# Widening the MoE expert-weight staging ring from six to twelve slots by reusing SBUF of finished phases

A Trainium2 kernel in raw Bass, reviewed for correctness before it was run.

## The reference

~~~python
import math
import jax, jax.numpy as jnp
from jax import lax
import numpy as np
D_MODEL = 1024
BATCH = 1
SEQ = 512
DEPTH = 1
CHUNK = 64
MEM_LEN = 256
HEAD_DIM = 64
SB_HEADS = 8
SB_WIDTH = SB_HEADS * HEAD_DIM
POOL_WINDOWS = (2, 4, 8, 16)
POOL_GROUPS = 4
POOL_GROUP_DIM = 64
POOL_WIDTH = POOL_GROUPS * POOL_GROUP_DIM
X_HEADS = 4
X_WIDTH = X_HEADS * HEAD_DIM
N_BRANCH = 3
IN_COLS = 3 * SB_WIDTH + POOL_WIDTH + X_WIDTH + N_BRANCH * D_MODEL
Q_BLOCK = 128
N_GROUPS = 4
EXPERTS_PER_GROUP = 4
N_EXPERTS = N_GROUPS * EXPERTS_PER_GROUP
TOP_K = 2
EXPERT_FF = 512
EPS = 1e-6
kernel_name = "stickbreak_pool_memxattn_hiermoe_trunk"
def rmsnorm(x, g):
    xf = x.astype(jnp.float32)
    y = xf * lax.rsqrt(jnp.mean(xf * xf, axis=-1, keepdims=True) + EPS)
    return (y * g.astype(jnp.float32)).astype(x.dtype)
def stick_breaking_attention(q, k, v):
    B, H, S, Dh = q.shape
    nb = S // Q_BLOCK
    scale = Dh ** -0.5
    qb = q.reshape(B, H, nb, Q_BLOCK, Dh).transpose(2, 0, 1, 3, 4)
    key_pos = jnp.arange(S)
    def block(args):
        qi, i = args
        z = jnp.einsum('bhqd,bhkd->bhqk', qi, k).astype(jnp.float32) * scale
        q_pos = i * Q_BLOCK + jnp.arange(Q_BLOCK)
        strict = key_pos[None, :] < q_pos[:, None]
        log_1m = jnp.where(strict, jax.nn.log_sigmoid(-z), 0.0)
        tail = lax.cumsum(log_1m, axis=3, reverse=True) - log_1m
        a = jnp.where(strict, jnp.exp(jax.nn.log_sigmoid(z) + tail), 0.0)
        return jnp.einsum('bhqk,bhkd->bhqd', a.astype(v.dtype), v)
    out = lax.map(block, (qb, jnp.arange(nb)))
    return out.transpose(1, 2, 0, 3, 4).reshape(B, H, S, Dh)
def multiscale_pool(u, w_pool, pool_scale):
    B, S, _ = u.shape
    ug = u.reshape(B, S, POOL_GROUPS, POOL_GROUP_DIM)
    pos = jnp.arange(1, S + 1, dtype=jnp.float32)
    outs = []
    for g, w in enumerate(POOL_WINDOWS):
        ch = ug[:, :, g].astype(jnp.float32)
        c = jnp.cumsum(ch, axis=1)
        c_lag = jnp.pad(c, ((0, 0), (w, 0), (0, 0)))[:, :S]
        mean = (c - c_lag) / jnp.minimum(pos, w)[None, :, None]
        outs.append(mean - ch)
    d = jnp.stack(outs, axis=2).astype(u.dtype)
    y = jnp.einsum('bsgc,gcd->bsgd', d, w_pool)
    return y.reshape(B, S, POOL_WIDTH) * pool_scale
def memory_cross_attention(qx, mem_n, w_kv_mem):
    B, S, _ = qx.shape
    M = mem_n.shape[1]
    q = qx.reshape(B, S, X_HEADS, HEAD_DIM)
    kv = mem_n @ w_kv_mem
    k = kv[..., :X_WIDTH].reshape(B, M, X_HEADS, HEAD_DIM)
    v = kv[..., X_WIDTH:].reshape(B, M, X_HEADS, HEAD_DIM)
    s = jnp.einsum('bqhd,bmhd->bhqm', q, k).astype(jnp.float32) * (HEAD_DIM ** -0.5)
    p = jax.nn.softmax(s, axis=-1).astype(v.dtype)
    o = jnp.einsum('bhqm,bmhd->bqhd', p, v)
    return o.reshape(B, S, X_WIDTH)
def hybrid_mixer(h, mem_n, w_in, w_pool, pool_scale, w_kv_mem, w_up_sb, w_up_pool, w_up_x, w_out):
    B, S, _ = h.shape
    z = h @ w_in
    o = 0
    q = z[..., o:o + SB_WIDTH]; o += SB_WIDTH
    k = z[..., o:o + SB_WIDTH]; o += SB_WIDTH
    v = z[..., o:o + SB_WIDTH]; o += SB_WIDTH
    u = z[..., o:o + POOL_WIDTH]; o += POOL_WIDTH
    qx = z[..., o:o + X_WIDTH]; o += X_WIDTH
    g = z[..., o:o + N_BRANCH * D_MODEL]
    def heads(t):
        return t.reshape(B, S, SB_HEADS, HEAD_DIM).transpose(0, 2, 1, 3)
    sb = stick_breaking_attention(heads(q), heads(k), heads(v))
    sb = sb.transpose(0, 2, 1, 3).reshape(B, S, SB_WIDTH)
    pl = multiscale_pool(u, w_pool, pool_scale)
    xa = memory_cross_attention(qx, mem_n, w_kv_mem)
    gates = jax.nn.sigmoid(g.astype(jnp.float32)).astype(h.dtype).reshape(B, S, N_BRANCH, D_MODEL)
    merged = (gates[:, :, 0] * (sb @ w_up_sb)
              + gates[:, :, 1] * (pl @ w_up_pool)
              + gates[:, :, 2] * (xa @ w_up_x))
    return merged @ w_out
def hierarchical_moe(h, w_group, b_group, w_router, b_router, w_gate, w_up, w_down):
    B, S, D = h.shape
    t = h.reshape(-1, D)
    T = t.shape[0]
    gl = (t @ w_group).astype(jnp.float32) + b_group.astype(jnp.float32)
    gp = jax.nn.softmax(gl, axis=-1)
    g_idx = jnp.argmax(gl, axis=-1)
    g_prob = jnp.take_along_axis(gp, g_idx[:, None], axis=1)[:, 0]
    el = ((t @ w_router).astype(jnp.float32) + b_router.astype(jnp.float32)).reshape(T, N_GROUPS, EXPERTS_PER_GROUP)
    el_sel = jnp.take_along_axis(el, g_idx[:, None, None], axis=1)[:, 0]
    top_v, top_i = lax.top_k(el_sel, TOP_K)
    wts = jax.nn.softmax(top_v, axis=-1) * g_prob[:, None]
    e_idx = g_idx[:, None] * EXPERTS_PER_GROUP + top_i
    gate = jnp.sum(jax.nn.one_hot(e_idx, N_EXPERTS, dtype=jnp.float32) * wts[..., None], axis=1)
    gate = gate.astype(t.dtype)
    out = jnp.zeros_like(t)
    for e in range(N_EXPERTS):
        a = jax.nn.silu(t @ w_gate[e]) * (t @ w_up[e])
        out = out + gate[:, e:e + 1] * (a @ w_down[e])
    return out.reshape(B, S, D)
def setup_inputs(seed: int = 0) -> dict:
    key = jax.random.key(seed)
    ks = jax.random.split(key, 24)
    f = jnp.float32
    L, D = DEPTH, D_MODEL
    def nrm(k, shape, fan_in):
        return jax.random.normal(k, shape, f) * (fan_in ** -0.5)
    def gain(k, shape):
        return 1.0 + 0.02 * jax.random.normal(k, shape, f)
    return {
        "x": jax.random.normal(ks[0], (BATCH, SEQ, D), f),
        "mem": jax.random.normal(ks[1], (BATCH, MEM_LEN, D), f),
        "norm_mix": gain(ks[2], (L, D)),
        "norm_mem": gain(ks[3], (L, D)),
        "w_in": nrm(ks[4], (L, D, IN_COLS), D),
        "w_pool": nrm(ks[5], (L, POOL_GROUPS, POOL_GROUP_DIM, POOL_GROUP_DIM), POOL_GROUP_DIM),
        "pool_scale": gain(ks[6], (L, POOL_WIDTH)),
        "w_kv_mem": nrm(ks[7], (L, D, 2 * X_WIDTH), D),
        "w_up_sb": nrm(ks[8], (L, SB_WIDTH, D), SB_WIDTH),
        "w_up_pool": nrm(ks[9], (L, POOL_WIDTH, D), POOL_WIDTH),
        "w_up_x": nrm(ks[10], (L, X_WIDTH, D), X_WIDTH),
        "w_out": nrm(ks[11], (L, D, D), D),
        "norm_ffn": gain(ks[12], (L, D)),
        "w_group": nrm(ks[13], (L, D, N_GROUPS), D),
        "b_group": 0.01 * jax.random.normal(ks[14], (L, N_GROUPS), f),
        "w_router": nrm(ks[15], (L, D, N_EXPERTS), D),
        "b_router": 0.01 * jax.random.normal(ks[16], (L, N_EXPERTS), f),
        "w_gate": nrm(ks[17], (L, N_EXPERTS, D, EXPERT_FF), D),
        "w_up": nrm(ks[18], (L, N_EXPERTS, D, EXPERT_FF), D),
        "w_down": nrm(ks[19], (L, N_EXPERTS, EXPERT_FF, D), EXPERT_FF),
        "norm_final": gain(ks[20], (D,)),
    }
def reference(x, mem, norm_mix, norm_mem, w_in, w_pool, pool_scale, w_kv_mem, w_up_sb, w_up_pool,
              w_up_x, w_out, norm_ffn, w_group, b_group, w_router, b_router, w_gate, w_up, w_down,
              norm_final):
    for l in range(DEPTH):
        h = rmsnorm(x, norm_mix[l])
        mem_n = rmsnorm(mem, norm_mem[l])
        x = x + hybrid_mixer(h, mem_n, w_in[l], w_pool[l], pool_scale[l], w_kv_mem[l],
                             w_up_sb[l], w_up_pool[l], w_up_x[l], w_out[l])
        h = rmsnorm(x, norm_ffn[l])
        x = x + hierarchical_moe(h, w_group[l], b_group[l], w_router[l], b_router[l],
                                 w_gate[l], w_up[l], w_down[l])
    return rmsnorm(x, norm_final)
_drawn_inputs = setup_inputs
def setup_inputs(seed=0):
    import zlib
    import numpy as np
    out = dict(_drawn_inputs(seed))
    spreads = {}
    factors = {'norm_mix': 2.848,
     'norm_mem': 8.0,
     'pool_scale': 11.289,
     'b_group': 35.248,
     'b_router': 52.688,
     'norm_final': 8.689,
     'norm_ffn': 8.0}
    for name, (base, spread) in spreads.items():
        noise = np.random.default_rng([zlib.crc32(name.encode()), seed]).standard_normal(out[name].shape)
        drawn = base * np.exp(spread * noise) if base else spread * noise
        out[name] = __import__('jax').numpy.asarray(drawn.astype(out[name].dtype))
    for name, factor in factors.items():
        out[name] = (out[name] * factor).astype(out[name].dtype)
    return out
~~~

## The kernel before

This version passed the check below.

Parts that the change does not touch are left out, as marked.

~~~python
from contextlib import ExitStack
import concourse.bass as bass
from concourse import mybir
F32 = mybir.dt.float32
F32R = mybir.dt.float32r
BF16 = mybir.dt.bfloat16
I32 = mybir.dt.int32
U32 = mybir.dt.uint32
ALU = mybir.AluOpType
ACT = mybir.ActivationFunctionType
AX_X = mybir.AxisListType.X
P = 128
EPS = 1e-6
BIG = 1e30
NEG = -float(2 ** 100)
D = 1024
S = 512
MEM = 256
DH = 64
HEADS = 8
XHEADS = 4
SBW = 512
PW = 256
XW = 256
NG, EPG, NE, FF = 4, 4, 16, 512
KD = D // P
TB = S // P
MB = MEM // P
COL_K, COL_V, COL_U, COL_QX, COL_G = 512, 1024, 1536, 1792, 2048
SCALE = DH ** -0.5
OVER = (2 * S - 1) // P
TILES = NE + OVER
SLOT_TILES = TILES + 1
NO_ROW = 4 * S
CW = 2048
SPLIT = 3
RAW = 3
RAW_MOE = 6
FULL = 64
C_KM, C_VM, C_QX, C_U, C_V, C_PAIR = 0, 1, 2, 3, 4, 6
C_MERGE = C_PAIR + HEADS // 2
PER_DP = 6
C_OUT = C_MERGE + PER_DP * (KD // 2)
C_MOE = C_OUT + 4
PER_E = 6
C_OVER = C_MOE + PER_E * NE
assert C_MOE % 2 == 0 and PER_DP % SPLIT == 0 and PER_E % SPLIT == 0
ZOFF = {0: 0, 1: 512, 3: 896, 2: 1024}
ZN = {sb: S - P * sb for sb in range(TB)}
ZW = 1280
def stage_map(base):
    at = {}
    o = base
    for name, size in (("const", 9216), ("ring_hi", 4 * CW * SPLIT), ("ring_lo", 4 * CW * SPLIT),
                       ("raw", 4 * CW * RAW), ("m", 98304), ("t", 30720)):
        at[name] = o
        o += size
    at["end"] = o
    return at
def build_trunk(nc, x, mem, norm_mix, norm_mem, w_in, w_pool, pool_scale, w_kv_mem, w_up_sb,
                w_up_pool, w_up_x, w_out, norm_ffn, w_group, b_group, w_router, b_router,
                w_gate, w_up, w_down, norm_final, out):
    base = (nc.sbuf_base + 63) // 64 * 64
    at = stage_map(base)
    assert at["end"] <= nc.sbuf_usable_end, at
    cursor = {}
    def sb(name, shape, dt, region, offset=None):
        size = 1
        for n in shape[1:]:
# ... lines 70 to 75 left out
    KB = 1024
# ... lines 77 to 163 left out
    sig = sb("sig", [P, 3, 2, S], F32, "t", 0)
    merged = sb("merged", [P, 2, S], F32, "t", 12 * KB)
    branch = sb("branch", [P, 2, S], F32, "t", 16 * KB)
    gffn_bc = sb("gffn_bc", [P, D], F32, "t", 24 * KB)
    x2 = sb("x2", [P, TB, D], F32, "m", 0)
    h2 = sb("h2", [P, TB, D], F32, "m", 16 * KB)
    h2T = sb("h2T", [P, TB, KD, P], F32, "t", 0)
    rt = [sb(f"rt{i}", [P, TB, NE], F32, "t", 16 * KB + 256 * i) for i in range(16)]
    onehot_b = sb("onehot_b", [P, TB, NE], BF16, "t", 20 * KB)
    cmp_t = sb("cmp_t", [P, OVER, NE], F32, "t", 21 * KB)
    picked = sb("picked", [P, 2, TB, NE], F32, "t", 22 * KB)
    picked_slot = sb("picked_slot", [P, 2, TB, NE], F32, "t", 22 * KB + 512)
    at_part = sb("at_part", [P, 2 * TB, P], F32, "m", 80 * KB)
    at_tile = sb("at_tile", [P, 2 * TB, SLOT_TILES], F32, "m", 84 * KB)
    ex_before = sb("ex_before", [P, NE, NE], F32, "m", 85 * KB)
    raw_b = sb("raw_b", [P, RAW_MOE - RAW, CW], F32, "m", 32 * KB)
    xe = sb("xe", [P, D], F32, "m", 56 * KB)
    xT_hi = sb("xT_hi", [P, D], F32R, "m", 60 * KB)
    xT_lo = sb("xT_lo", [P, D], F32R, "m", 64 * KB)
    silu_g = sb("silu_g", [P, FF], F32, "m", 68 * KB)
    act_e = sb("act_e", [P, FF], F32, "m", 70 * KB)
    aT_hi = sb("aT_hi", [P, FF], F32R, "m", 72 * KB)
    aT_lo = sb("aT_lo", [P, FF], F32R, "m", 74 * KB)
    ye = sb("ye", [P, D], F32, "m", 76 * KB)
    y_in = sb("y_in", [P, TB, 2, D], F32, "m", 16 * KB)
    junk2 = sb("junk2", [P, D], F32, "m", 88 * KB)
    gfin_bc = sb("gfin_bc", [P, D], F32, "m", 92 * KB)
    ps = nc.alloc_psum_tensor("ps", [P, 8 * 512], F32)
    def bank(b, n=1):
        return ps[:, 512 * b:512 * (b + n)]
    h2_rows = nc.dram_tensor("h2_rows", [S, D], F32, kind="Internal").ap()
    y_rows = nc.dram_tensor("y_rows", [2 * S, D], F32, kind="Internal").ap()
    ctx = ExitStack()
    with ctx:
        sems = {}
        def sem(name):
            sems[name] = ctx.enter_context(nc.semaphore(name))
            return sems[name]
        consts_ready = sem("consts_ready")
        consts_mem = sem("consts_mem")
        gain_in = sem("gain_in")
        mem_in = sem("mem_in")
        sp_free = sem("sp_free")
        x_in = [sem(f"x_in{t}") for t in range(TB)]
        small_in = sem("small_in")
        raw_full = [sem(f"raw_full{s}") for s in range(RAW_MOE)]
        hi_ready = sem("hi_ready")
        lo_ready = sem("lo_ready")
        chunk_used = sem("chunk_used")
        act_c = sem("act_c")
# ... lines 214 to 294 left out
        at_ps = sem("at_ps")
        at_h = sem("at_h")
        at_l = sem("at_l")
        y_a = sem("y_a")
        y_v = sem("y_v")
        y_out = sem("y_out")
        y_back = [sem(f"y_back{t}") for t in range(TB)]
        comb_ready = sem("comb_ready")
        res_ready = sem("res_ready")
        out_done = sem("out_done")
        block = ctx.enter_context(nc.Block())
        def raw_slot(c):
            c0 = c[0]
            if c0 < C_MOE:
                return raw_a[:, c0 % RAW, :], raw_full[c0 % RAW]
            s = (c0 - C_MOE) % RAW_MOE
            return (raw_a[:, s, :] if s < RAW else raw_b[:, s - RAW, :]), raw_full[s]
        def raw_count(c):
            c0, i, per = c
            if c0 < C_MOE:
                n = c0 // RAW + 1
                return FULL * n if i is None else FULL * n + i * (FULL * (per // RAW))
            m = c0 - C_MOE
            s = m % RAW_MOE
            before = len(range(s, C_MOE, RAW)) if s < RAW else 0
            n = before + m // RAW_MOE + 1
            return FULL * n if i is None else FULL * n + i * (FULL * (per // RAW_MOE))
        def upto(c, less=0):
            c0, i, per = c
            n = c0 + 1 - less
            return n if i is None else n + i * per
        def split_hi(act, c, width=CW):
            buf, full = raw_slot(c)
            act.wait_ge(full, raw_count(c))
            if c[0] >= SPLIT or c[1] is not None:
                act.wait_ge(chunk_used, upto(c, SPLIT))
            act.activation(ring_hi[:, c[0] % SPLIT, 0:width], buf[:, 0:width], ACT.Copy).then_inc(hi_ready, 1)
        def split_lo(dve, c, width=CW):
            buf, _ = raw_slot(c)
            s = c[0] % SPLIT
            dve.wait_ge(hi_ready, upto(c))
            dve.tensor_tensor(ring_lo[:, s, 0:width], buf[:, 0:width],
                              ring_hi[:, s, 0:width].bitcast(F32), ALU.subtract).then_inc(lo_ready, 1)
        def K(c0, i=None, per=0):
            return (c0, i, per)
        def after(eng, c):
            eng.wait_ge(chunk_used, upto(c))
        def width_of(c0):
            if C_MERGE <= c0 < C_OUT:
                return (CW, CW, CW, CW // 2, CW // 4, CW // 4)[(c0 - C_MERGE) % PER_DP]
# ... lines 345 to 350 left out
        def _(sp):
# ... lines 352 to 355 left out
            def load(c, pieces):
                buf, full = raw_slot(c)
                for (a, b, shape), src in pieces:
                    dst = buf[:, a:b].rearrange("p (k n) -> p k n", k=shape)
                    sp.dma_start(dst, src).then_inc(full, FULL // len(pieces))
            def rows(w, k0, k1, c0, c1):
                return w[k0 * P:k1 * P, c0:c1].rearrange("(k p) n -> p k n", p=P)
            win = w_in[0]
# ... lines 364 to 369 left out
            for i, c0 in ((C_U, COL_U),):
                sp.wait_ge(lo_ready, i - RAW + 1)
                load(K(i), [((0, CW, KD), rows(win, 0, KD, c0, c0 + 256))])
            for kh in range(2):
                sp.wait_ge(lo_ready, C_V + kh - RAW + 1)
                load(K(C_V + kh), [((0, CW, 4), rows(win, 4 * kh, 4 * kh + 4, COL_V, COL_V + SBW))])
            for pr in range(HEADS // 2):
                sp.wait_ge(lo_ready, C_PAIR + pr - RAW + 1)
                load(K(C_PAIR + pr), [((0, 1024, KD), rows(win, 0, KD, pr * P, pr * P + P)),
                                      ((1024, 2048, KD), rows(win, 0, KD, COL_K + pr * P, COL_K + pr * P + P))])
            with sp.Fori(0, KD // 2) as dp:
                branch_col = sp.snap(dp * 256)
                for g in range(3):
                    c = K(C_MERGE + g, dp, PER_DP)
                    sp.wait_ge(lo_ready, upto(c, RAW))
                    col = COL_G + g * D
                    load(c, [((0, CW, KD), win[:, bass.ds(dp * 256 + col, 256)].rearrange("(k p) n -> p k n", p=P))])
                for j, (w, kk) in enumerate(((w_up_sb, 4), (w_up_pool, 2), (w_up_x, 2))):
                    c = K(C_MERGE + 3 + j, dp, PER_DP)
                    sp.wait_ge(lo_ready, upto(c, RAW))
                    sp.sem_inc(sp_free, 1)
                    load(c, [((0, kk * 256, kk), w[0][:, bass.ds(branch_col, 256)].rearrange("(k p) n -> p k n", p=P))])
            for i in range(4):
                half, kh = divmod(i, 2)
                sp.wait_ge(lo_ready, C_OUT + i - RAW + 1)
                load(K(C_OUT + i), [((0, CW, 4), rows(w_out[0], 4 * kh, 4 * kh + 4, half * 512, half * 512 + 512))])
            def expert_in(c, i, e):
                k0 = 2 * i * P
                load(c, [((0, CW // 2, 2), w_gate[0, e, k0:k0 + 2 * P, :].rearrange("(k p) n -> p k n", p=P)),
                         ((CW // 2, CW, 2), w_up[0, e, k0:k0 + 2 * P, :].rearrange("(k p) n -> p k n", p=P))])
            def expert_out(c, i, e):
                k0 = 2 * i * P
                load(c, [((0, CW, 2), w_down[0, e, k0:k0 + 2 * P, :].rearrange("(k p) n -> p k n", p=P))])
            for i in range(4):
                s = i % RAW_MOE
                if s < RAW:
                    last = max(c for c in range(C_MOE) if c % RAW == s)
                    sp.wait_ge(lo_ready, last + 1)
                else:
                    after(sp, K(C_OUT + 3))
                expert_in(K(C_MOE + i), i, 0)
            for i in range(2):
                c = K(C_MOE + 4 + i)
                after(sp, K(C_OUT + 3))
                expert_in(c, i, 1)
            for i in range(2, 4):
                c = K(C_MOE + 4 + i)
                sp.wait_ge(lo_ready, upto(c, RAW_MOE))
                expert_in(c, i, 1)
            for i in range(2):
                c = K(C_MOE + 8 + i)
                sp.wait_ge(lo_ready, upto(c, RAW_MOE))
                expert_out(c, i, 0)
            with sp.Fori(0, NE - 2) as j:
                for i in range(4):
                    c = K(C_MOE + 10 + i, j, PER_E)
                    sp.wait_ge(lo_ready, upto(c, RAW_MOE))
                    expert_in(c, i, j + 2)
                for i in range(2):
                    c = K(C_MOE + 14 + i, j, PER_E)
                    sp.wait_ge(lo_ready, upto(c, RAW_MOE))
                    expert_out(c, i, j + 1)
            for i in range(2):
                c = K(C_OVER - 2 + i)
                sp.wait_ge(lo_ready, upto(c, RAW_MOE))
                expert_out(c, i, NE - 1)
            sp.wait_ge(route_ready, 1)
            n_over = sp.value_load(tab[0:1, 0:1], min_val=0, max_val=OVER)
            with sp.Fori(0, OVER) as j:
                with sp.If(n_over > j):
                    e = sp.value_load(tab[0:1, bass.ds(j + 1, 1)], min_val=0, max_val=NE - 1)
                    for i in range(4):
                        c = K(C_OVER + i, j, PER_E)
                        sp.wait_ge(lo_ready, upto(c, RAW_MOE))
                        expert_in(c, i, e)
                    for i in range(2):
                        c = K(C_OVER + 4 + i, j, PER_E)
                        sp.wait_ge(lo_ready, upto(c, RAW_MOE))
                        expert_out(c, i, e)
                sp.nop()
            for t in range(TB):
                sp.wait_ge(res_ready, t + 1)
                sp.dma_start(out[0, t * P:(t + 1) * P, :], x2[:, t, :]).then_inc(out_done, 16)
            sp.wait_ge(out_done, 16 * TB)
        @block.gpsimd
        def _(pool):
            n_step = [0]
            def step(ins):
                n_step[0] += 1
                ins.then_inc(consts_mem, 1)
                pool.wait_ge(consts_mem, n_step[0])
            step(pool.memset(eps_c[:, :], EPS))
            step(pool.memset(ident[:, :], 0.0))
            step(pool.affine_select(out=ident[:, :], in_=ident[:, :], compare_op=ALU.not_equal, fill=1.0,
                                    base=0, pattern=[[-1, P]], channel_multiplier=1))
            step(pool.memset(tri_f[:, :], 0.0))
            step(pool.affine_select(out=tri_f[:, :], in_=tri_f[:, :], compare_op=ALU.is_gt, fill=-1.0,
                                    base=0, pattern=[[1, P]], channel_multiplier=-1))
            step(pool.memset(negmask[:, :], 0.0))
            step(pool.affine_select(out=negmask[:, :], in_=negmask[:, :], compare_op=ALU.is_gt, fill=NEG,
                                    base=0, pattern=[[1, P]], channel_multiplier=-1))
# ... lines 471 to 473 left out
            step(pool.memset(ones_b[:, :], 1.0))
            step(pool.iota(pos[:, :], pattern=[[1, 16]], base=1, channel_multiplier=0,
                           allow_small_or_imprecise_dtypes=True))
            step(pool.iota(jm[:, :], pattern=[[1, NE]], base=-64, channel_multiplier=0,
                           allow_small_or_imprecise_dtypes=True))
            step(pool.iota(e128[:, :], pattern=[[P, NE]], base=0, channel_multiplier=0,
                           allow_small_or_imprecise_dtypes=True))
            step(pool.memset(wp[:, :, :], 0.0))
            step(pool.iota(slot_no[:, :], pattern=[[1, P]], base=0, channel_multiplier=0))
            step(pool.iota(tile_no[:, :], pattern=[[1, SLOT_TILES]], base=0, channel_multiplier=0))
            step(pool.iota(pair_id[:, :], pattern=[[1, 2], [2 * P, TB]], base=-NO_ROW, channel_multiplier=2,
                           allow_small_or_imprecise_dtypes=True))
            pool.sem_inc(consts_ready, 1)
            for g in range(4):
                lo = DH * (g % 2)
                pool.dma_start(wp[lo:lo + DH, g // 2, lo:lo + DH], w_pool[0, g]).then_inc(small_in, 16)
            pool.dma_start(wr[:, :, 0:NG], w_group[0].rearrange("(k p) n -> p k n", p=P)).then_inc(small_in, 16)
            pool.dma_start(wr[:, :, NG:NG + NE], w_router[0].rearrange("(k p) n -> p k n", p=P)).then_inc(small_in, 16)
            pool.dma_start(bias_bc[:, 0:NG], b_group[0:1, :].broadcast_to([P, NG])).then_inc(small_in, 16)
            pool.dma_start(bias_bc[:, NG:NG + NE], b_router[0:1, :].broadcast_to([P, NE])).then_inc(small_in, 16)
            pool.wait_ge(b_used, 3)
            pool.dma_start(gffn_bc[:, :], norm_ffn[0:1, :].broadcast_to([P, D])).then_inc(gffn_in, 16)
            after(pool, K(C_OUT - 4))
            pool.dma_start(x2[:, :, :], x[0].rearrange("(t p) d -> p t d", p=P)).then_inc(xres_in, 16)
            after(pool, K(C_OUT + 1))
            pool.dma_start(gfin_bc[:, :], norm_final.rearrange("(a d) -> a d", a=1).broadcast_to([P, D])).then_inc(gfin_in, 16)
            for t in range(TB):
                pool.wait_ge(h2_ready, t + 1)
                pool.dma_start(h2_rows[t * P:(t + 1) * P, :], h2[:, t, :]).then_inc(h2_out, 16)
            after(pool, K(C_OUT + 3))
            pool.memset(xe[:, :], 0.0).then_inc(xe_clear, 1)
            pool.wait_ge(xe_clear, 1)
            pool.wait_ge(h2_out, 16 * TB)
            pool.wait_ge(rows_ready, 1)
            def x_load(tile, n):
                if n is not None:
                    pool.wait_ge(xe_ps, n)
                    pool.sem_inc(pool_free, 1)
                pool.tensor_copy(x_col[:, :], x_row[:, bass.ds(tile, 1)]).then_inc(x_col_set, 1)
                pool.wait_ge(x_col_set, tile + 1)
                pool.sem_inc(pool_free, 1)
                pool.indirect_dma_start(xe[:, :], None, h2_rows[:, :],
                                        bass.IndirectOffsetOnAxis(x_col[:, :].bitcast(U32), 0),
                                        bounds_check=S - 1, oob_is_err=False).then_inc(xe_in, 16)
            def y_store(tile, n):
                pool.wait_ge(y_a, n)
                pool.wait_ge(y_v, n)
                pool.sem_inc(pool_free, 1)
                pool.tensor_copy(y_col[:, :], y_row[:, bass.ds(tile, 1)]).then_inc(y_col_set, 1)
                pool.wait_ge(y_col_set, tile + 1)
                pool.sem_inc(pool_free, 1)
                pool.indirect_dma_start(y_rows[:, :], bass.IndirectOffsetOnAxis(y_col[:, :].bitcast(U32), 0),
                                        ye[:, :], None, bounds_check=2 * S - 1, oob_is_err=False).then_inc(y_out, 16)
            x_load(0, None)
            x_load(1, 1)
            with pool.Fori(0, NE - 1) as j:
                x_load(j + 2, j + 2)
                y_store(j, j + 1)
            y_store(NE - 1, NE)
            pool.wait_ge(route_ready, 1)
            n_over = pool.value_load(tab[0:1, 0:1], min_val=0, max_val=OVER)
            with pool.Fori(0, OVER) as j:
                with pool.If(n_over > j):
                    x_load(j + NE + 1, j + NE + 1)
                    y_store(j + NE, j + NE + 1)
                    pool.wait_ge(y_out, (j + NE + 1) * 16)
                pool.nop()
            pool.wait_ge(y_out, 16 * NE)
            for t in range(TB):
                pool.dma_start(y_in[:, t, :, :], y_rows[2 * t * P:2 * (t + 1) * P, :].rearrange("(p r) d -> p r d", r=2)) \
                    .then_inc(y_back[t], 16)
        @block.scalar
        def _(act):
            def root(cols, n):
                act.wait_ge(ss_ready, n)
                act.activation(std[:, cols], ss[:, cols], ACT.Sqrt, scale=1.0 / D, bias=eps_c[:, :]) \
                   .then_inc(std_ready, cols.stop - cols.start)
            act.wait_ge(mem_in, 16)
            for b in range(MB):
                if b:
                    act.wait_ge(ss_ready, b)
                act.activation(junk[:, :], memn[:, b, :], ACT.Square, accum_out=ss[:, b:b + 1]).then_inc(ss_ready, 1)
            act.wait_ge(consts_ready, 1)
            root(slice(0, MB), MB)
            split_hi(act, K(0))
            for t in range(TB):
                act.wait_ge(x_in[t], 16)
                act.wait_ge(ss_ready, MB + t)
                act.activation(junk[:, :], xn[:, t, :], ACT.Square, accum_out=ss[:, MB + t:MB + t + 1]).then_inc(ss_ready, 1)
            root(slice(MB, MB + TB), MB + TB)
            split_hi(act, K(1))
# ... lines 565 to 589 left out
            def qk_hi(n, b):
# ... lines 591 to 594 left out
                dst = (k_hi if n % 2 else q_hi)[:, n // 2 % 2, :]
                act.activation(dst, bank(b), ACT.Copy, scale=1.0 if n % 2 else SCALE).then_inc(qk_h, 1)
            def cross_exp(r):
                act.wait_ge(xs_max, r + 1)
# ... lines 599 to 668 left out
            for t in range(TB + 1):
                if t < TB:
                    act.wait_ge(x2_ready, t + 1)
                    act.wait_ge(ss_ready, MB + TB + t)
                    act.activation(junk2[:, :], x2[:, t, :], ACT.Square, accum_out=ss[:, 8 + t:9 + t]).then_inc(ss_ready, 1)
                    root(slice(8 + t, 9 + t), MB + TB + t + 1)
                if t >= 1:
# ... lines 676 to 680 left out
            act.activation(ex[:, :, 0:5], ex[:, :, 0:5], ACT.Exp).then_inc(r_exp, 1)
            def xe_hi(n):
                act.wait_ge(xe_ps, n)
                act.activation(xT_hi[:, :], bank(2, 2), ACT.Copy).then_inc(xe_h, 1)
            def silu(c):
                after(act, c)
                act.activation(silu_g[:, :], bank(0), ACT.Silu).then_inc(silu_ready, 1)
            def aT_h(n):
                act.wait_ge(at_ps, n)
                act.activation(aT_hi[:, :], bank(4), ACT.Copy).then_inc(at_h, 1)
            def y_half(c, stored):
                after(act, c)
                if stored is not None:
                    act.wait_ge(y_out, stored)
                act.activation(ye[:, 0:512], bank(5), ACT.Copy).then_inc(y_a, 1)
            xe_hi(1)
            for i in range(4):
                if i > 0:
                    split_hi(act, K(C_MOE + i + 2))
            silu(K(C_MOE + 3))
            xe_hi(2)
            for i in range(PER_E):
                split_hi(act, K(C_MOE + 4 + i + 2))
                if i == 1:
                    aT_h(1)
                if i == 3:
                    silu(K(C_MOE + 7))
                    xe_hi(3)
            y_half(K(C_MOE + 9), None)
            with act.Fori(0, NE - 2) as j:
                for i in range(PER_E):
                    split_hi(act, K(C_MOE + 10 + i + 2, j, PER_E))
                    if i == 1:
                        aT_h(j + 2)
                    if i == 3:
                        silu(K(C_MOE + 13, j, PER_E))
                        xe_hi(j + 4)
                y_half(K(C_MOE + 15, j, PER_E), (j + 1) * 16)
            aT_h(NE)
            y_half(K(C_OVER - 1), 16 * (NE - 1))
            act.wait_ge(route_ready, 1)
            n_over = act.value_load(tab[0:1, 0:1], min_val=0, max_val=OVER)
            with act.Fori(0, OVER) as j:
                with act.If(n_over > j):
                    for i in range(PER_E):
                        split_hi(act, K(C_OVER + i, j, PER_E))
                    silu(K(C_OVER + 3, j, PER_E))
                    xe_hi(j + NE + 2)
                    aT_h(j + NE + 1)
                    y_half(K(C_OVER + 5, j, PER_E), (j + NE) * 16)
                act.nop()
            for t in range(TB):
                act.wait_ge(comb_ready, t + 1)
                act.wait_ge(ss_ready, MB + 2 * TB + t)
                act.activation(junk2[:, :], x2[:, t, :], ACT.Square, accum_out=ss[:, 12 + t:13 + t]).then_inc(ss_ready, 1)
                root(slice(12 + t, 13 + t), MB + 2 * TB + t + 1)
        @block.tensor
        def _(pe):
            def chunk(c):
                pe.wait_ge(lo_ready, upto(c))
                s = c[0] % SPLIT
                return ring_hi[:, s, :], ring_lo[:, s, :]
            pe.wait_ge(consts_ready, 1)
            pe.wait_ge(gain_in, 48)
            pe.transpose(bank(7)[:, 0:2 * KD + 2], gain_rows[:, :], ident[0:2 * KD + 2, 0:2 * KD + 2]).then_inc(gains_ps, 1)
            for b in range(4):
                if b == 0:
                    pe.wait_ge(xn_ready, MB)
                for k in (2 * b, 2 * b + 1):
                    for m in range(MB):
                        o = (k % 2) * MEM + m * P
                        ins = pe.transpose(bank(b)[:, o:o + P], memn[:, m, k * P:(k + 1) * P], ident[:, :])
                ins.then_inc(memT_ps, 1)
            pe.wait_ge(xn_ready, MB + TB)
            pe.wait_ge(gains_ready, 1)
            for k in range(KD):
# ... lines 757 to 775 left out
            ins.then_inc(chunk_used, 1)
            def proj(b, wh, wl, o0, step):
                for k in range(KD):
                    o = o0 + k * step
# ... lines 780 to 821 left out
            def cross_out(r):
                pe.wait_ge(xt_l, r + 1)
                pe.wait_ge(pool_l if r == 0 else xo_l, 2 if r == 0 else r)
                for h in range(2):
                    for m in range(MB):
# ... lines 827 to 829 left out
            def project_qk(n, b):
                wh, wl = chunk(K(C_PAIR + n // 2))
                if n >= 4:
                    pe.wait_ge(z_ps, n - 2)
                proj(b, wh, wl, 1024 * (n % 2), P).then_inc(chunk_used if n % 2 else q_ps, 1)
            cross_scores(0)
            pe.wait_ge(pool_d, 2)
# ... lines 837 to 954 left out
            def logits(t):
# ... lines 956 to 963 left out
                if t == TB - 1:
                    ins.then_inc(lg_ps, 1)
            out_block(0)
            out_block(1)
# ... lines 968 to 992 left out
            def x_transpose(n, read):
# ... lines 994 to 998 left out
                ins.then_inc(xe_ps, 1)
            def gate_up(n, c0, i, j, before):
                if i == 0:
                    pe.wait_ge(xe_l, n)
                    if before is not None:
                        pe.wait_ge(act_ready, before)
                wh, wl = chunk(K(c0 + i, j, PER_E))
                for kk in range(2):
# ... lines 1007 to 1012 left out
            def a_transpose(n, read):
# ... lines 1014 to 1018 left out
                ins.then_inc(at_ps, 1)
            def down(n, c0, j, read):
                pe.wait_ge(at_l, n)
                if read is not None:
# ... lines 1023 to 1051 left out
            down(NE, C_OVER - 2, None, NE - 1)
            pe.wait_ge(route_ready, 1)
            n_over = pe.value_load(tab[0:1, 0:1], min_val=0, max_val=OVER)
            with pe.Fori(0, OVER) as j:
# ... lines 1056 to 1063 left out
        def _(dve):
# ... lines 1065 to 1069 left out
            def rsqrt(cols, n):
                dve.wait_ge(ss_ready, n)
                link(dve.tensor_scalar(ms[:, cols], ss[:, cols], 1.0 / D, EPS, ALU.mult, ALU.add))
                dve.wait_ge(std_ready, n)
# ... lines 1074 to 1085 left out
            for t in range(TB):
                dve.tensor_scalar(xn[:, t, :], xn[:, t, :], rstd[:, MB + t:MB + t + 1], None, ALU.mult).then_inc(xn_ready, 1)
            split_lo(dve, K(1))
            dve.wait_ge(gains_ready, 1)
# ... lines 1090 to 1185 left out
            for n in range(HEADS + 2):
                z = bank(3 * (n % 2), 3)[:, 0:ZW]
                if n < HEADS:
# ... lines 1189 to 1192 left out
                    dve.wait_ge(z_ln, n + 1)
                    dve.scalar_tensor_tensor(soft[:, :], z, 0.0, soft[:, :], ALU.max, ALU.add).then_inc(z_soft, 1)
                    dve.wait_ge(soft_h, n + 1)
                    dve.tensor_tensor(soft_lo[:, :], soft[:, :], soft_hi[:, :].bitcast(F32), ALU.subtract).then_inc(soft_l, 1)
# ... lines 1197 to 1215 left out
            with dve.Fori(0, KD // 2) as dp:
                for i in range(PER_DP):
                    split_lo(dve, K(C_MERGE + i + 2, dp, PER_DP), width_of(C_MERGE + (i + 2) % PER_DP))
                    if i >= 3:
# ... lines 1220 to 1227 left out
                        if j > 0:
                            dve.tensor_tensor(merged[:, :, :], merged[:, :, :], branch[:, :, :], ALU.add) \
                               .then_inc(b_add if j == 1 else mg_ready, 1)
                dve.wait_ge(mg_h, dp + 1)
                dve.tensor_tensor(mgT_lo[:, bass.ds(dp * 2, 2), :], merged[:, :, :],
# ... lines 1233 to 1240 left out
            dve.tensor_tensor(x2[:, :, 0:512], bank(0, 4).rearrange("p (t n) -> p t n", t=TB),
                              x2[:, :, 0:512], ALU.add).then_inc(x2_half, 1)
            split_lo(dve, K(C_MOE))
            dve.wait_ge(gffn_in, 16)
            dve.wait_ge(x2_half, 1)
            for t in range(TB + 1):
                if t < TB:
                    if t < TB - 1:
                        dve.wait_ge(o_ps, t + 1)
                    else:
                        after(dve, K(C_OUT + 3))
                    dve.tensor_tensor(x2[:, t, 512:1024], bank(4 + t), x2[:, t, 512:1024], ALU.add).then_inc(x2_ready, 1)
                if t >= 1:
                    dve.wait_ge(h2T_ps, t)
                    dve.tensor_copy(h2T[:, t - 1, 4:8, :], bank(2 * ((t - 1) % 2) + 1)).then_inc(h2T_v, 1)
                if t < TB:
                    rsqrt(slice(8 + t, 9 + t), MB + TB + t + 1)
                    dve.scalar_tensor_tensor(h2[:, t, :], x2[:, t, :], rstd[:, 8 + t:9 + t], gffn_bc[:, :],
                                             ALU.mult, ALU.mult).then_inc(h2_ready, 1)
            dve.wait_ge(lg_ps, 1)
            lgw = NG + NE
            for t in range(TB):
# ... lines 1263 to 1319 left out
            for r in range(2):
                cs = slice(r * TB, (r + 1) * TB)
                dve.tensor_tensor(at_part[:, cs, :], slot_no[:, :].unsqueeze(1).broadcast_to([P, TB, P]),
                                  part_i[:, cs].unsqueeze(2).broadcast_to([P, TB, P]), ALU.is_equal).then_inc(sel_ready, 1)
            dve.wait_ge(rows_ps, 1)
            link(dve.tensor_scalar(y_row[:, :], bank(6)[:, 0:SLOT_TILES], float(NO_ROW), None, ALU.add))
# ... lines 1326 to 1334 left out
            link(dve.tensor_copy(rt[13][:, 0, 0:1], incl[:, NE - 1:NE]))
            dve.tensor_copy(tab[:, :], rt[13][:, 0, 0:8]).then_inc(route_ready, 1)
            dve.wait_ge(r_exp, 1)
            link(dve.tensor_reduce(sm[0][:, :], ex[:, :, 0:NG], AX_X, ALU.add))
# ... lines 1339 to 1342 left out
            link(dve.tensor_tensor(wts[:, 1, :], wts[:, 0, :], e2, ALU.mult))
            def xe_lo(n):
                dve.wait_ge(xe_h, n)
                dve.tensor_tensor(xT_lo[:, :], bank(2, 2), xT_hi[:, :].bitcast(F32), ALU.subtract).then_inc(xe_l, 1)
            def gated(n):
                dve.wait_ge(silu_ready, n)
                dve.tensor_tensor(act_e[:, :], bank(1), silu_g[:, :], ALU.mult).then_inc(act_ready, 1)
            def aT_l(n):
                dve.wait_ge(at_h, n)
                dve.tensor_tensor(aT_lo[:, :], bank(4), aT_hi[:, :].bitcast(F32), ALU.subtract).then_inc(at_l, 1)
            def y_half(c, stored):
                after(dve, c)
                if stored is not None:
                    dve.wait_ge(y_out, stored)
                dve.tensor_copy(ye[:, 512:1024], bank(6)).then_inc(y_v, 1)
            xe_lo(1)
            for i in range(1, 4):
                split_lo(dve, K(C_MOE + i + 2))
            gated(1)
            xe_lo(2)
            for i in range(PER_E):
                split_lo(dve, K(C_MOE + 4 + i + 2))
                if i == 1:
                    aT_l(1)
                if i == 3:
                    gated(2)
                    xe_lo(3)
            y_half(K(C_MOE + 9), None)
            with dve.Fori(0, NE - 2) as j:
                for i in range(PER_E):
                    split_lo(dve, K(C_MOE + 10 + i + 2, j, PER_E))
                    if i == 1:
                        aT_l(j + 2)
                    if i == 3:
                        gated(j + 3)
                        xe_lo(j + 4)
                y_half(K(C_MOE + 15, j, PER_E), (j + 1) * 16)
            aT_l(NE)
            y_half(K(C_OVER - 1), 16 * (NE - 1))
            n_over = dve.value_load(tab[0:1, 0:1], min_val=0, max_val=OVER)
            with dve.Fori(0, OVER) as j:
                with dve.If(n_over > j):
                    for i in range(PER_E):
                        split_lo(dve, K(C_OVER + i, j, PER_E))
                    gated(j + NE + 1)
                    xe_lo(j + NE + 2)
                    aT_l(j + NE + 1)
                    y_half(K(C_OVER + 5, j, PER_E), (j + NE) * 16)
                dve.nop()
            dve.wait_ge(gfin_in, 16)
            for t in range(TB + 1):
                if t < TB:
                    dve.wait_ge(y_back[t], 16)
                    link(dve.scalar_tensor_tensor(x2[:, t, :], y_in[:, t, 0, :], wts[:, 0, t:t + 1], x2[:, t, :],
                                                  ALU.mult, ALU.add))
                    dve.scalar_tensor_tensor(x2[:, t, :], y_in[:, t, 1, :], wts[:, 1, t:t + 1], x2[:, t, :],
                                             ALU.mult, ALU.add).then_inc(comb_ready, 1)
                if t >= 1:
# ... lines 1401 to 1404 left out
_INS = ["x", "mem", "norm_mix", "norm_mem", "w_in", "w_pool", "pool_scale", "w_kv_mem", "w_up_sb", "w_up_pool",
        "w_up_x", "w_out", "norm_ffn", "w_group", "b_group", "w_router", "b_router", "w_gate", "w_up", "w_down",
        "norm_final"]
def kernel(**inputs):
# ... lines 1409 to 1413 left out
    for name in _INS:
        a = np.ascontiguousarray(inputs[name])
        arrays[f"in_{name}"] = a
        args.append(nc.dram_tensor(f"in_{name}", a.shape, mybir.dt.from_np(a.dtype), kind="ExternalInput").ap())
    args.append(nc.dram_tensor("out_0", (1, S, D), F32, kind="ExternalOutput").ap())
# ... lines 1419 to 1422 left out
~~~

## The change

The change lets expert-weight loads run further ahead of the splits by giving the MoE phase twelve staging slots instead of six. The six new slots lie over memory that the mixer and router no longer need: `h2`, `junk2`, `h2T` and the routing scratch. The expert loops on SP, ACT and DVE are unrolled by two so that each chunk's slot stays static. Overflow tiles keep a six-slot ring, and `gfin_bc` and the last Square's scratch move out of the way of the new slots.

~~~diff
--- before.py
+++ after.py
@@ -34,18 +34,19 @@
 NO_ROW = 4 * S
 CW = 2048
 SPLIT = 3
 RAW = 3
-RAW_MOE = 6
+RAW_MOE = 12
+RAW_OVER = 6
 FULL = 64
 C_KM, C_VM, C_QX, C_U, C_V, C_PAIR = 0, 1, 2, 3, 4, 6
 C_MERGE = C_PAIR + HEADS // 2
 PER_DP = 6
 C_OUT = C_MERGE + PER_DP * (KD // 2)
 C_MOE = C_OUT + 4
 PER_E = 6
 C_OVER = C_MOE + PER_E * NE
-assert C_MOE % 2 == 0 and PER_DP % SPLIT == 0 and PER_E % SPLIT == 0
+assert PER_DP % SPLIT == 0 and PER_E % SPLIT == 0 and RAW_MOE == 2 * PER_E and NE % 2 == 0
 ZOFF = {0: 0, 1: 512, 3: 896, 2: 1024}
 ZN = {sb: S - P * sb for sb in range(TB)}
 ZW = 1280
 def stage_map(base):
@@ -175,9 +176,16 @@
     picked_slot = sb("picked_slot", [P, 2, TB, NE], F32, "t", 22 * KB + 512)
     at_part = sb("at_part", [P, 2 * TB, P], F32, "m", 80 * KB)
     at_tile = sb("at_tile", [P, 2 * TB, SLOT_TILES], F32, "m", 84 * KB)
     ex_before = sb("ex_before", [P, NE, NE], F32, "m", 85 * KB)
-    raw_b = sb("raw_b", [P, RAW_MOE - RAW, CW], F32, "m", 32 * KB)
+    raw_moe = [raw_a[:, s, :] for s in range(RAW)] + [
+        sb(f"raw{RAW + s}", [P, CW], F32, region, o * KB)[:, :] for s, (region, o) in enumerate((
+            ("m", 32), ("m", 40), ("m", 48),
+            ("m", 16), ("m", 24),
+            ("m", 88),
+            ("t", 0), ("t", 8),
+            ("t", 16)))]
+    assert len(raw_moe) == RAW_MOE
     xe = sb("xe", [P, D], F32, "m", 56 * KB)
     xT_hi = sb("xT_hi", [P, D], F32R, "m", 60 * KB)
     xT_lo = sb("xT_lo", [P, D], F32R, "m", 64 * KB)
     silu_g = sb("silu_g", [P, FF], F32, "m", 68 * KB)
@@ -186,9 +194,10 @@
     aT_lo = sb("aT_lo", [P, FF], F32R, "m", 74 * KB)
     ye = sb("ye", [P, D], F32, "m", 76 * KB)
     y_in = sb("y_in", [P, TB, 2, D], F32, "m", 16 * KB)
     junk2 = sb("junk2", [P, D], F32, "m", 88 * KB)
-    gfin_bc = sb("gfin_bc", [P, D], F32, "m", 92 * KB)
+    gfin_bc = sb("gfin_bc", [P, D], F32, "m", 80 * KB)
+    junk3 = sb("junk3", [P, D], F32, "m", 84 * KB)
     ps = nc.alloc_psum_tensor("ps", [P, 8 * 512], F32)
     def bank(b, n=1):
         return ps[:, 512 * b:512 * (b + n)]
     h2_rows = nc.dram_tensor("h2_rows", [S, D], F32, kind="Internal").ap()
@@ -306,20 +315,22 @@
         def raw_slot(c):
             c0 = c[0]
             if c0 < C_MOE:
                 return raw_a[:, c0 % RAW, :], raw_full[c0 % RAW]
-            s = (c0 - C_MOE) % RAW_MOE
-            return (raw_a[:, s, :] if s < RAW else raw_b[:, s - RAW, :]), raw_full[s]
+            s = (c0 - C_MOE) % RAW_MOE if c0 < C_OVER else (c0 - C_OVER) % RAW_OVER
+            return raw_moe[s], raw_full[s]
         def raw_count(c):
             c0, i, per = c
             if c0 < C_MOE:
-                n = c0 // RAW + 1
-                return FULL * n if i is None else FULL * n + i * (FULL * (per // RAW))
-            m = c0 - C_MOE
-            s = m % RAW_MOE
-            before = len(range(s, C_MOE, RAW)) if s < RAW else 0
-            n = before + m // RAW_MOE + 1
-            return FULL * n if i is None else FULL * n + i * (FULL * (per // RAW_MOE))
+                n, ring = c0 // RAW + 1, RAW
+            else:
+                m = c0 - C_MOE if c0 < C_OVER else c0 - C_OVER
+                ring = RAW_MOE if c0 < C_OVER else RAW_OVER
+                s = m % ring
+                n = (len(range(s, C_MOE, RAW)) if s < RAW else 0) + m // ring + 1
+                if c0 >= C_OVER:
+                    n += (C_OVER - C_MOE) // RAW_MOE
+            return FULL * n if i is None else FULL * n + i * (FULL * (per // ring))
         def upto(c, less=0):
             c0, i, per = c
             n = c0 + 1 - less
             return n if i is None else n + i * per
@@ -400,52 +411,49 @@
             def expert_out(c, i, e):
                 k0 = 2 * i * P
                 load(c, [((0, CW, 2), w_down[0, e, k0:k0 + 2 * P, :].rearrange("(k p) n -> p k n", p=P))])
             for i in range(4):
-                s = i % RAW_MOE
-                if s < RAW:
-                    last = max(c for c in range(C_MOE) if c % RAW == s)
+                if i < RAW:
+                    last = max(c for c in range(C_MOE) if c % RAW == i)
                     sp.wait_ge(lo_ready, last + 1)
                 else:
                     after(sp, K(C_OUT + 3))
                 expert_in(K(C_MOE + i), i, 0)
-            for i in range(2):
-                c = K(C_MOE + 4 + i)
-                after(sp, K(C_OUT + 3))
-                expert_in(c, i, 1)
-            for i in range(2, 4):
-                c = K(C_MOE + 4 + i)
-                sp.wait_ge(lo_ready, upto(c, RAW_MOE))
-                expert_in(c, i, 1)
-            for i in range(2):
-                c = K(C_MOE + 8 + i)
-                sp.wait_ge(lo_ready, upto(c, RAW_MOE))
-                expert_out(c, i, 0)
-            with sp.Fori(0, NE - 2) as j:
-                for i in range(4):
-                    c = K(C_MOE + 10 + i, j, PER_E)
-                    sp.wait_ge(lo_ready, upto(c, RAW_MOE))
-                    expert_in(c, i, j + 2)
-                for i in range(2):
-                    c = K(C_MOE + 14 + i, j, PER_E)
-                    sp.wait_ge(lo_ready, upto(c, RAW_MOE))
-                    expert_out(c, i, j + 1)
+            for i in range(4):
+                if i == 2:
+                    sp.wait_ge(h2_out, 16 * TB)
+                expert_in(K(C_MOE + 4 + i), i, 1)
+            sp.wait_ge(ss_ready, MB + 2 * TB)
+            expert_out(K(C_MOE + 8), 0, 0)
+            sp.wait_ge(lg_ps, 1)
+            expert_out(K(C_MOE + 9), 1, 0)
+            sp.wait_ge(route_ready, 1)
+            with sp.Fori(0, NE // 2 - 1) as j:
+                for n in range(2):
+                    e = sp.snap(j * 2 + n)
+                    for i in range(4):
+                        c = K(C_MOE + 10 + PER_E * n + i, j, RAW_MOE)
+                        sp.wait_ge(lo_ready, upto(c, RAW_MOE))
+                        expert_in(c, i, e + 2)
+                    for i in range(2):
+                        c = K(C_MOE + 14 + PER_E * n + i, j, RAW_MOE)
+                        sp.wait_ge(lo_ready, upto(c, RAW_MOE))
+                        expert_out(c, i, e + 1)
             for i in range(2):
                 c = K(C_OVER - 2 + i)
                 sp.wait_ge(lo_ready, upto(c, RAW_MOE))
                 expert_out(c, i, NE - 1)
-            sp.wait_ge(route_ready, 1)
             n_over = sp.value_load(tab[0:1, 0:1], min_val=0, max_val=OVER)
             with sp.Fori(0, OVER) as j:
                 with sp.If(n_over > j):
                     e = sp.value_load(tab[0:1, bass.ds(j + 1, 1)], min_val=0, max_val=NE - 1)
                     for i in range(4):
                         c = K(C_OVER + i, j, PER_E)
-                        sp.wait_ge(lo_ready, upto(c, RAW_MOE))
+                        sp.wait_ge(lo_ready, upto(c, RAW_OVER))
                         expert_in(c, i, e)
                     for i in range(2):
                         c = K(C_OVER + 4 + i, j, PER_E)
-                        sp.wait_ge(lo_ready, upto(c, RAW_MOE))
+                        sp.wait_ge(lo_ready, upto(c, RAW_OVER))
                         expert_out(c, i, e)
                 sp.nop()
             for t in range(TB):
                 sp.wait_ge(res_ready, t + 1)
@@ -492,12 +500,10 @@
             pool.dma_start(bias_bc[:, 0:NG], b_group[0:1, :].broadcast_to([P, NG])).then_inc(small_in, 16)
             pool.dma_start(bias_bc[:, NG:NG + NE], b_router[0:1, :].broadcast_to([P, NE])).then_inc(small_in, 16)
             pool.wait_ge(b_used, 3)
             pool.dma_start(gffn_bc[:, :], norm_ffn[0:1, :].broadcast_to([P, D])).then_inc(gffn_in, 16)
-            after(pool, K(C_OUT - 4))
+            after(pool, K(C_OUT - 1))
             pool.dma_start(x2[:, :, :], x[0].rearrange("(t p) d -> p t d", p=P)).then_inc(xres_in, 16)
-            after(pool, K(C_OUT + 1))
-            pool.dma_start(gfin_bc[:, :], norm_final.rearrange("(a d) -> a d", a=1).broadcast_to([P, D])).then_inc(gfin_in, 16)
             for t in range(TB):
                 pool.wait_ge(h2_ready, t + 1)
                 pool.dma_start(h2_rows[t * P:(t + 1) * P, :], h2[:, t, :]).then_inc(h2_out, 16)
             after(pool, K(C_OUT + 3))
@@ -524,8 +530,9 @@
                 pool.sem_inc(pool_free, 1)
                 pool.indirect_dma_start(y_rows[:, :], bass.IndirectOffsetOnAxis(y_col[:, :].bitcast(U32), 0),
                                         ye[:, :], None, bounds_check=2 * S - 1, oob_is_err=False).then_inc(y_out, 16)
             x_load(0, None)
+            pool.dma_start(gfin_bc[:, :], norm_final.rearrange("(a d) -> a d", a=1).broadcast_to([P, D])).then_inc(gfin_in, 16)
             x_load(1, 1)
             with pool.Fori(0, NE - 1) as j:
                 x_load(j + 2, j + 2)
                 y_store(j, j + 1)
@@ -706,17 +713,19 @@
                 if i == 3:
                     silu(K(C_MOE + 7))
                     xe_hi(3)
             y_half(K(C_MOE + 9), None)
-            with act.Fori(0, NE - 2) as j:
-                for i in range(PER_E):
-                    split_hi(act, K(C_MOE + 10 + i + 2, j, PER_E))
-                    if i == 1:
-                        aT_h(j + 2)
-                    if i == 3:
-                        silu(K(C_MOE + 13, j, PER_E))
-                        xe_hi(j + 4)
-                y_half(K(C_MOE + 15, j, PER_E), (j + 1) * 16)
+            with act.Fori(0, NE // 2 - 1) as j:
+                for n in range(2):
+                    step = act.snap(j * 2 + n)
+                    for i in range(PER_E):
+                        split_hi(act, K(C_MOE + 10 + PER_E * n + i + 2, j, RAW_MOE))
+                        if i == 1:
+                            aT_h(step + 2)
+                        if i == 3:
+                            silu(K(C_MOE + 13 + PER_E * n, j, RAW_MOE))
+                            xe_hi(step + 4)
+                    y_half(K(C_MOE + 15 + PER_E * n, j, RAW_MOE), (step + 1) * 16)
             aT_h(NE)
             y_half(K(C_OVER - 1), 16 * (NE - 1))
             act.wait_ge(route_ready, 1)
             n_over = act.value_load(tab[0:1, 0:1], min_val=0, max_val=OVER)
@@ -731,9 +740,9 @@
                 act.nop()
             for t in range(TB):
                 act.wait_ge(comb_ready, t + 1)
                 act.wait_ge(ss_ready, MB + 2 * TB + t)
-                act.activation(junk2[:, :], x2[:, t, :], ACT.Square, accum_out=ss[:, 12 + t:13 + t]).then_inc(ss_ready, 1)
+                act.activation(junk3[:, :], x2[:, t, :], ACT.Square, accum_out=ss[:, 12 + t:13 + t]).then_inc(ss_ready, 1)
                 root(slice(12 + t, 13 + t), MB + 2 * TB + t + 1)
         @block.tensor
         def _(pe):
             def chunk(c):
@@ -1367,17 +1376,19 @@
                 if i == 3:
                     gated(2)
                     xe_lo(3)
             y_half(K(C_MOE + 9), None)
-            with dve.Fori(0, NE - 2) as j:
-                for i in range(PER_E):
-                    split_lo(dve, K(C_MOE + 10 + i + 2, j, PER_E))
-                    if i == 1:
-                        aT_l(j + 2)
-                    if i == 3:
-                        gated(j + 3)
-                        xe_lo(j + 4)
-                y_half(K(C_MOE + 15, j, PER_E), (j + 1) * 16)
+            with dve.Fori(0, NE // 2 - 1) as j:
+                for n in range(2):
+                    step = dve.snap(j * 2 + n)
+                    for i in range(PER_E):
+                        split_lo(dve, K(C_MOE + 10 + PER_E * n + i + 2, j, RAW_MOE))
+                        if i == 1:
+                            aT_l(step + 2)
+                        if i == 3:
+                            gated(step + 3)
+                            xe_lo(step + 4)
+                    y_half(K(C_MOE + 15 + PER_E * n, j, RAW_MOE), (step + 1) * 16)
             aT_l(NE)
             y_half(K(C_OVER - 1), 16 * (NE - 1))
             n_over = dve.value_load(tab[0:1, 0:1], min_val=0, max_val=OVER)
             with dve.Fori(0, OVER) as j:
~~~

## The check

The check is the build for the chip, then a run in the instruction-level simulator with its race detector on. The run must end, and the outputs must be finite and agree with the reference within bounds. The ways it can end:

A. it passes
B. a data race: two accesses to the same memory (SBUF, PSUM or DRAM) that nothing orders, a PSUM bank conflict among them
C. a semaphore race: a wait that different increments can meet, or an increment or clear that is not ordered with a wait and can change what the wait sees
D. deadlock or hang: instructions wait on each other for ever, whether the build finds the cycle, the simulator stops, or the run times out
E. NaN or inf turns up in an output or on the way
F. wrong values: finite, but they differ from the reference by more than the check allows
G. a read of memory that was never written or still holds another tile's data, or an access out of bounds
H. the build refuses the kernel: no space, an operand or instruction that the hardware rules do not allow, or a check of the builder such as low-precision accumulation
I. the chip stops the program with an error

## The review, before the run

Constants: C_MOE = 38, C_OUT = 34, C_OVER = 134. Each slot is 8 KB.

**Ring arithmetic.**
- Loop chunks on ACT and DVE are m = 12 + 6n + i, so slots 0..11 are each met once per trip. Seven trips reach m = 95.
- SP covers m = 10..93 in its seven trips, then 94 and 95.
- `raw_count` for slot 0: 13 mixer fills, so m = 0 waits for 14 fills and m = 12 for 15. Each trip adds `per // ring` = 1.
- Overflow adds 96 / 12 = 8 fills per slot, which matches the main ring.
- SP's overflow wait at j = 0 is 129 + i. The last main-ring user of slot i is chunk 122 + i, which needs only 123 + i. The final need, 134, is reachable.
- Expert indices: `e + 2` is at most 15 and `e + 1` at most 14.
- The change leaves PE alone, since it uses only `upto` and the three-slot split ring.

**Hang.** SP now waits for `route_ready` before its loop, with chunks up to m = 9 already issued. Routing needs no later chunk: the visible splits of m = 3..5 and beyond come after it on ACT and DVE. The wait of 10 on `ss_ready` is 2 + 4 + 4 Squares. `h2_out` reaches 64 and `lg_ps` reaches 1. No cycle found.

**New slots, region by region.**
- Slots 3–5 (m 32..56) are the old `raw_b`, still behind `after(sp, K(C_OUT + 3))`. Slots 4 and 5 inherit that wait by SP program order.
- Slot 8 (m 88..96) lies over `junk2`. The last Square raises `ss_ready` to 10. Safe.
- Slot 9 (t 0..8) lies over `h2T`. `lg_ps` follows the last logits matmul. Safe.
- Slots 10 and 11 (t 8..24) lie over the rest of `h2T` and the routing scratch, up to `picked_slot`. Both loads follow `route_ready`. DVE still reads `ex` afterwards, but `ex` appears to be allocated apart from `rt`. `gffn_bc` at t 24 is not touched.
- `gfin_bc` (m 80) replaces `at_part`. Its DMA follows `rows_ready`, so PE's reads should be finished. `junk3` (m 84..88) is written only after `comb_ready`.
- `y_in` (m 16..48) covers slots 3, 4, 6 and 7. `y_out` at 16·NE, plus the per-trip overflow wait, puts it after their last splits.

**Slots 6 and 7 (m 16..32, over `h2`) deserve the least trust.** Their only new guard is `sp.wait_ge(h2_out, 16 * TB)`. That proves that the stores into `h2_rows` finished reading `h2`. It does not cover the other reader: PE transposes `h2` into the banks that become `h2T`, and signals `h2T_ps`.

`h2[:, t, :]` sits at m 16 + 4t KB, so `h2[:, 3, :]` is m 28..32, inside slot 7 (m 24..32).

Tiles 0..2 are covered indirectly. At t = 3 DVE runs `dve.wait_ge(h2T_ps, t)` before it writes `h2[:, 3, :]` and raises `h2_ready` to 4. So three transpose groups precede the last store.

For tile 3, `h2_ready` = 4 releases two independent consumers: the Pool store and PE's last transpose group. SP waits for the first only. It then issues `expert_in(K(C_MOE + 4 + i), i, 1)` for i = 3, whose DMA overwrites m 24..32.

The waits that would imply the transposes are done, `lg_ps` and `route_ready`, come later in SP's program. `after(sp, K(C_OUT + 3))` is earlier than `h2[:, 3, :]` itself. The Trainium skill's architecture overview says engines run in parallel and synchronize only through semaphores, and no semaphore chain leads from that PE read to this DMA write.

In time the store's round trip probably outlasts eight transposes, so values would likely come out right. A happens-before detector would still report the pair. The PE lines are elided, but `h2_ready`, `h2T_ps` and the bank copies leave little doubt that PE reads `h2`. A wait for `h2T_ps` to reach 4 before chunk C_MOE + 7 would close it.

**Other.** Delaying the `x2` load to `K(C_OUT - 1)` only strengthens its guard. There are six more semaphores, and the new slots stay inside their regions (96 KB and 30 KB). Numerics are unchanged.

Chances: A 0.19, B 0.70, C 0.02, D 0.03, E 0.01, F 0.02, G 0.01, H 0.02, I 0.00.

Forecast: B

## The result

The version failed with a data race.

~~~text
RaceCondition: Single-core race (core 0)
WRITE(raw7_175) without proper synchronization with prior op READ(h2_146) which is PE instruction #2020, but this WRITE is only synchronized with PE instructions through #2011. The current op is SDMA packets on HWDGE queue of SP (qSPDynamicHW) engines 0,1,2,3,4,5,6,7,8,9,10,11,12,13,14,15 (#65 on engine 0).
Prior Instruction I-2908 :  PE Matmult wait:S[h2T_v]>=2 out=[dt.float32@ps_set+1024:[[4096, 128], [1, 128]]] in=[dt.float32@ident_49_set:[[128, 128], [1, 128]], dt.float32@h2_146_set+3072:[[4096, 128], [1, 128]]] start_tensor_calc=True stop_tensor_calc=True is_transpose=True tile_size=(128, 128) tile_position=(0, 0) 
Current Instruction I-304 :  SP DMACopy out=[dt.float32@raw7_175_set+1024:[[2048, 128], [512, 2], [1, 512]]] in=[dt.float32@in_w_up_set+917504:[[512, 128], [65536, 2], [1, 512]]] queue=qSPDynamicHW mode=Copy oob_is_err=True cce_op=AluOpType.bypass single_packet=False ant_dge_precooked=True  update:S[raw_full7]+=32
~~~

## The repair

A later version passed the same check. Against the failing version:

~~~diff
--- before.py
+++ after.py
@@ -415,18 +415,19 @@
                 if i < RAW:
                     last = max(c for c in range(C_MOE) if c % RAW == i)
                     sp.wait_ge(lo_ready, last + 1)
                 else:
                     after(sp, K(C_OUT + 3))
                 expert_in(K(C_MOE + i), i, 0)
             for i in range(4):
                 if i == 2:
                     sp.wait_ge(h2_out, 16 * TB)
+                    sp.wait_ge(h2T_ps, TB)
                 expert_in(K(C_MOE + 4 + i), i, 1)
             sp.wait_ge(ss_ready, MB + 2 * TB)
             expert_out(K(C_MOE + 8), 0, 0)
             sp.wait_ge(lg_ps, 1)
             expert_out(K(C_MOE + 9), 1, 0)
             sp.wait_ge(route_ready, 1)
             with sp.Fori(0, NE // 2 - 1) as j:
                 for n in range(2):
                     e = sp.snap(j * 2 + n)
~~~

## Why

**The fault.** The change lays staging slots 6 and 7 over `h2`, through the entries `("m", 16), ("m", 24)` in `raw_moe`. `h2` is at m 16 KB and holds four tiles of 4 KB per partition. Slot 7 covers m 24 to 32 KB, which is exactly `h2[:, 2, :]` and `h2[:, 3, :]`. In the version before, `raw_b` started at m 32 KB and did not touch `h2`.

Two engines read each `h2` tile once `h2_ready` allows it. Pool stores it to `h2_rows` and raises `h2_out`. PE transposes it into PSUM, and DVE waits for that group with `dve.wait_ge(h2T_ps, t)`. The only new guard on SP before the loads of slots 6 and 7 is `sp.wait_ge(h2_out, 16 * TB)`, which covers the stores and says nothing of the transposes of tile 3.

**Decoding the message.**
- The write goes to `raw7` at element offset 1024 and raises `raw_full7` by 32. That is the second of two pieces, since `FULL // 2` = 32.
- The source offset in `w_up` is 917504. Subtracting one expert (1024 × 512 = 524288) leaves 393216 = 768 × 512, so the row is 768 = 2·3·128. This is `expert_in(K(C_MOE + 4 + i), i, 1)` with i = 3.
- 1024 elements are 4 KB, so the write starts at m 28 KB.
- The read is at `h2` + 3072 elements, which is 12 KB, so it also starts at m 28 KB. It is the first 128 columns of tile 3, transposed into bank 2 (offset 1024).

The two accesses overlap in that block.

**Why tile 3 is the one reported.** At t = 3 DVE waits for `h2T_ps` ≥ 3 before it writes `h2[:, 3, :]` and raises `h2_ready` to 4. The store of tile 3 waits for that value, and SP waits for that store. SP is therefore ordered after the transposes of tiles 0 to 2. This agrees with "only synchronized with PE instructions through #2011", while the read is #2020. It also explains why slot 6, over tiles 0 and 1, and the `w_gate` piece, over tile 2, were not reported.

For tile 3, the fourth `h2_ready` releases the Pool store and the last transpose group side by side. No chain leads from that group to this load. `lg_ps` and `route_ready` would imply that it had finished, but SP waits for them only after it has issued this load.

**The repair.** One line does the work: `sp.wait_ge(h2T_ps, TB)`, beside the `h2_out` wait under `if i == 2`. With four groups counted, SP cannot issue the slot 6 and slot 7 loads until PE has finished reading all of `h2`. The edge runs directly from the reader to the overwriting DMA, so it cures the race and does not merely silence the report. Slot 6 did not need it. The rest of the printed hunk is unchanged context. The repaired version passed, which also shows that the other reused regions and the new loop counts satisfy this check.

**What is not settled.** The PE lines that issue the transposes and raise `h2T_ps` are left out, so the count of one increment per tile is inferred from DVE's waits and from the repair. The failing run stopped at the race, so whether its output values would have been right was not run.

## On a chip

The order is missing on a chip too: if the `w_up` DMA landed before PE had read tile 3, PE would transpose expert weights in place of normalised rows, and nothing in the kernel would detect it. That rests on the code and on the Trainium skill's "Trainium Architecture — The Big Picture", which says engines synchronise only through semaphores. Whether the Pool store usually takes long enough to hide it is shown by nothing here.

## The review in hindsight

The review was right, down to the tile, the slot and the chunk. The deciding step was to list every reader of the reused `h2` and ask what each wait proves: "It does not cover the other reader: PE transposes `h2` into the banks that become `h2T`, and signals `h2T_ps`."

It then followed the indirect chain through DVE, found that this chain stops at tile 3, and named "`h2[:, 3, :]` is m 28..32, inside slot 7". The tool reported that address and that chunk, in its `w_up` piece. Its proposed wait, `h2T_ps` reaching 4 before chunk C_MOE + 7, is the repair in substance.

The remark that the store "probably outlasts eight transposes" is a guess that no run shows. The forecast did not depend on it.

## What to carry to other kernels

When a buffer is laid over memory of an earlier phase, list every reader and writer of the old contents and look for each one for a wait, before the overwrite in the program of the engine that issues it, that implies the access has finished. Two consumers on different engines released by the same semaphore are not ordered with each other by it, so the completion of one does not by itself show that the other has finished. An indirect chain may cover all tiles but the last, because the producer's next step, which would have waited for the reader, no longer stands before the overwrite. A wait that comes later in the same program does not protect a DMA already issued.
